# A change to a kernel

A Trainium2 kernel in raw Bass. Each change is traced through the code before it is run; then its result is given, and at the end why.

## The inputs

From the reference program:

~~~python
D_MODEL = 1024
BATCH = 1
SEQ = 256
DEPTH = 2
GRID_W = 64
CTX_LEN = 256
N_MIXERS = 3
N_MOD = 9
FFN_DIM = 2816
EPS = 1e-6
HYENA_ORDER = 2
HYENA_SHORT_K = 3
HYENA_EMB = 33
HYENA_BANDS = (HYENA_EMB - 1) // 2
HYENA_FILTER_HIDDEN = 64
HYENA_FAST_DECAY = 0.3
HYENA_SLOW_DECAY = 1.5
HYENA_DECAY_TARGET = 1e-2
SSM_INNER = 2 * D_MODEL
SSM_HEAD_DIM = 64
SSM_HEADS = SSM_INNER // SSM_HEAD_DIM
SSM_GROUPS = 8
HEADS_PER_GROUP = SSM_HEADS // SSM_GROUPS
SSM_STATE = 128
SSM_CONV_K = 3
SSM_CHUNK = 128
SSM_BC_DIM = SSM_GROUPS * SSM_STATE
SSM_CONV_DIM = SSM_INNER + 2 * SSM_BC_DIM
SSM_IN_DIM = SSM_INNER + SSM_CONV_DIM + 2 * SSM_HEADS
MLA_HEADS = 16
MLA_NOPE = 64
MLA_ROPE = 32
MLA_V = 64
MLA_Q_RANK = 768
MLA_KV_RANK = 256
MLA_QK = MLA_NOPE + MLA_ROPE
MLA_SCALE = MLA_QK ** -0.5
MLA_DOWN = MLA_Q_RANK + MLA_KV_RANK + MLA_ROPE
ROPE_AXIS = MLA_ROPE // 2
ROPE_BASE = 10000.0
Q_BLOCK = 128
N_HYENA = (DEPTH + N_MIXERS - 1) // N_MIXERS
N_MLA = DEPTH // N_MIXERS
~~~

The reference program's inputs, by name, type and shape:

~~~text
x: float32 [1, 256, 1024]
c: float32 [1, 1024]
ctx: float32 [1, 256, 1024]
c_ctx: float32 [1024]
ada_w: float32 [2, 1024, 9216]
ada_b: float32 [2, 9216]
ffn_in: float32 [2, 2, 1024, 5632]
ffn_out: float32 [2, 2, 2816, 1024]
hy_in_w: float32 [1, 1024, 3072]
hy_in_b: float32 [1, 3072]
hy_conv_w: float32 [1, 3, 3072]
hy_conv_b: float32 [1, 3072]
hy_pos_w1: float32 [1, 33, 64]
hy_pos_b1: float32 [1, 64]
hy_freq: float32 [1, 64]
hy_pos_w2: float32 [1, 64, 64]
hy_pos_b2: float32 [1, 64]
hy_pos_w3: float32 [1, 64, 4096]
hy_bias: float32 [1, 2, 1024]
hy_out_w: float32 [1, 1024, 1024]
hy_out_b: float32 [1, 1024]
mb_in_w: float32 [1, 1024, 6208]
mb_conv_w: float32 [1, 3, 4096]
mb_conv_b: float32 [1, 4096]
mb_dt_bias: float32 [1, 2, 32]
mb_A_log: float32 [1, 2, 32]
mb_D: float32 [1, 32]
mb_norm_w: float32 [1, 2048]
mb_out_w: float32 [1, 2048, 1024]
mla_w_down: float32 [0, 1024, 1056]
mla_q_norm: float32 [0, 768]
mla_w_uq: float32 [0, 768, 1536]
mla_kv_norm: float32 [0, 256]
mla_w_ukv: float32 [0, 256, 2048]
mla_w_o: float32 [0, 1024, 1024]
final_norm_w: float32 [1024]
~~~

## The kernel

This version passes the check below. Parts that the changes do not touch are left out, as marked.

~~~python
from contextlib import ExitStack, contextmanager
import concourse.bass as bass
from concourse import mybir
F32 = mybir.dt.float32
F32R = mybir.dt.float32r
ALU = mybir.AluOpType
ACT = mybir.ActivationFunctionType
AX = mybir.AxisListType
P = 128
D = 1024
DT = D // P
L = 256
NT = 2 * L
FFN = 2816
FT = FFN // P
INNER = 2048
IT = INNER // P
# ... lines 18 to 21 left out
CONVT = 32
MB_IN = 6208
EPS = 1e-6
CW = 2048
MODT = 9 * DT
# ... lines 27 to 45 left out
V_MB_CW = 272
V_MB_CB = 368
V_MB_NORM = 400
V_FINAL = 416
# ... lines 50 to 58 left out
        self.eng, self.sem, self.base, self.n = eng, sem, 0, 0
# ... lines 60 to 87 left out
        for name, add in (("w", w), ("q", q), ("h", h), ("gate", gate),
                          ("conv", conv), ("zf", zf), ("norm", norm)):
            plan[name] += add
def build(nc, t, out, kscr, afscr, cscr):
# ... lines 92 to 121 left out
    MBOUT = Place(plan, w=8, h=DT)
    plan_ffn("11")
    plan_norm("fin", 0)
    with ExitStack() as ctx:
        top = [16512]
        def at(name, shape, dt, offset):
            return nc.alloc_sbuf_tensor_at(name, shape, dt, offset=offset)
# ... lines 129 to 138 left out
        def sem(name):
            return ctx.enter_context(nc.semaphore(name))
        KB = 1024
        hT = sb("hT", [DT, NT])
        o_xh = room(16 * KB)
        o_xl = room(16 * KB)
        assert o_xl == o_xh + 16 * KB
        xhl = at("xhl", [P, 2, DT, NT], F32R, o_xh)
        xh, xl = xhl[:, 0], xhl[:, 1]
        xt = at("xt", [P, DT, NT], F32, o_xl)
# ... lines 149 to 156 stand in the diff
        dft = at("dft", [P, 1280], F32, big + 20 * KB)
        dfh = at("dfh", [P, 1280], F32R, big + 25 * KB)
        dfl = at("dfl", [P, 1280], F32R, big + 30 * KB)
        cst = at("cst", [2 * DT, P], F32, big + 35 * KB)
        scp = at("scp", [P, DT, 32], F32, big + 36 * KB)
        cT = at("cT", [P, 2 * DT], F32, big + 37 * KB)
        kev = at("kev", [P, 512], F32, big + 38 * KB)
        w3 = at("w3", [P, 2 * D], F32, big + 40 * KB)
        hpk = at("hpk", [P, HPK], F32, big + 48 * KB)
        decay = at("decay", [P, 2, D], F32, big + 56 * KB)
        feh = [at(f"feh{i}", [P, 2, 2, 512], F32R, o) for i, o in enumerate((o_xl, big + 64 * KB))]
        fel = [at(f"fel{i}", [P, 2, 2, 512], F32R, o) for i, o in enumerate((o_xl + 8 * KB, big + 72 * KB))]
        hsm = at("hsm", [P, 5, L], F32, big + 80 * KB)
        xb = at("xb", [P, 2, 24, L], F32, big)
# ... lines 171 to 178 stand in the diff
        mwh1 = at("mwh1", [P, CW], F32R, big + 32 * KB)
        o_raw = top[0]
        raw = [sb(f"raw{i}", [CW]) for i in range(2)]
        o_w = room(32 * KB)
        ada_k = raw + [at(f"ada_k{i}", [P, CW], F32, o) for i, o in enumerate(
            (o_w, o_w + 16 * KB, o_xh, o_xh + 8 * KB, o_w + 8 * KB, o_w + 24 * KB))]
        wh = [at(f"wh{i}", [P, CW], F32R, o_w + i * 8 * KB) for i in range(2)]
        wl = [at(f"wl{i}", [P, CW], F32R, o_w + (2 + i) * 8 * KB) for i in range(2)]
# ... lines 187 to 189 left out
        def core(name, cols, parts=P):
# ... lines 191 to 202 left out
        tt = [sb(f"tt{i}", [NT]) for i in range(4)]
# ... lines 204 to 206 left out
        pp = [sb(f"pp{i}", [NT]) for i in range(2)]
        csx = tt[0:2] + pp + [at(f"csx{i}", [P, 2 * L], F32, o_raw + (MBOUT.w + 1) % 2 * 8 * KB + 2 * i * KB)
                             for i in range(4)]
        tapv = pp + tt[2:4]
        ppn = pp + tt[0:2]
        inverse = at("inverse", [P, 4, P], F32, o_tt + 8 * KB)
        mirror = [at(f"mirror{i}", [P, 4, L], F32, big + (72 + 4 * i) * KB) for i in range(2)]
        odd = [at(f"odd{i}", [P, 4, P], F32, big + (80 + 2 * i) * KB) for i in range(2)]
# ... lines 215 to 227 left out
        mods = [sb(f"mods{i}", [MODT, 2]) for i in range(2)]
# ... lines 229 to 238 left out
        bank = [banks[i // 2][:, i % 2, :] for i in range(8)]
# ... lines 240 to 242 left out
        w_used = sem("w_used")
# ... lines 244 to 261 left out
        h_done = sem("h_done")
# ... lines 263 to 281 left out
        dve_own = sem("dve_own")
# ... lines 283 to 287 left out
        s_par = sem("s_par")
        s_set = sem("s_set")
        sc_done = sem("sc_done")
        hid_mm = sem("hid_mm")
        hid_arg = sem("hid_arg")
        hid_sin = sem("hid_sin")
# ... lines 294 to 299 stand in the diff
        spec_out = sem("spec_out")
        spec_st = [sem(f"spec_st{i}") for i in range(2)]
        spec_ld = sem("spec_ld")
        hy_ready = sem("hy_ready")
        hy_half = sem("hy_half")
        y_hi = sem("y_hi")
# ... lines 306 to 376 left out
        def _(sp):
# ... lines 378 to 395 left out
            def ada_stream(pl, order, src, cols, ada_pl, loads, pieces, every, bases):
                begin(pl)
                for j, chunk in enumerate(order):
# ... lines 399 to 403 left out
                    if j == 1:
                        if pl.w:
                            sp.wait_ge(w_used, pl.w)
# ... lines 407 to 431 left out
            for k in range(DT):
                if k == 2:
                    sp.dma_start(hT[:], rows(t["x_t"])).then_inc(s_x, 16)
# ... lines 435 to 461 left out
            sp.wait_ge(w_lo, MBOUT.w - 1)
# ... lines 463 to 465 left out
            sp.wait_ge(w_used, ZP.w + 8)
# ... lines 467 to 481 left out
            for j in range(1, DT):
                sp.wait_ge(w_lo, MBOUT.w - 1 + j)
# ... lines 484 to 498 left out
        def _(act):
            def split_hi(n, cols, r_slot, r_uses, w_free):
                act.wait_ge(raw_in[r_slot], r_uses * 16)
                if w_free is not None and w_free > 0:
                    act.wait_ge(w_used, w_free)
                return act.activation(wh[n % 2][:, 0:cols], raw[r_slot][:, 0:cols], ACT.Copy).then_inc(w_hi, 1)
# ... lines 505 to 508 left out
            def hi_tile(q, uses, dst, src=None):
                act.wait_ge(p_ready, uses)
                act.activation(dst, src if src is not None else pp[q % 2][:, :], ACT.Copy).then_inc(p_hi, 1)
            def root(key, n=NT):
# ... lines 513 to 515 left out
                act.activation(rs[:, 0:j], bank[7][:, 0:j], ACT.Sqrt, bias=eps[:, 0:1],
                               scale=1.0 / D).then_inc(rms_done, 1)
# ... lines 518 to 539 left out
            def ffn(key, layer, k0, ada, after, n=NT):
                pi, po = ffn_in[key], ffn_out[key]
# ... lines 542 to 547 left out
                def pair(i, last):
                    act.wait_ge(w_used, i * 2 + (pi.w + 1))
                    act.wait_ge(p_ready, i * 2 + pi.q)
                    if n == L:
                        for u in range(2):
                            act.activation(tt[2 + u][:, 0:n], bank[u][:, n:2 * n], ACT.Copy).then_inc(half_in, 1)
                        if last:
                            split_hi(po.w, OUT_COLS, po.raw % 2, po.raw // 2 + 1, po.w - 1)
                        else:
                            next_hi(pi, i, 0, 2, ahead=2)
                        for u in range(2):
                            act.wait_ge(half_sum, i * 2 + u + 1)
                            act.activation(tt[u][:, 0:n], tt[2 + u][:, 0:n], ACT.Silu).then_inc(gate_ready, 1)
                        act.wait_ge(w_used, i * 2 + (pi.w + 2))
                        for u in range(2):
                            act.activation(acc[:, u * n:u * n + n], bank[2 + u][:, n:2 * n], ACT.Copy).then_inc(half_in, 1)
                        if last:
                            next_hi(po, 0, 0, 4, OUT_COLS)
                        else:
                            next_hi(pi, i, 0, 2, ahead=3)
                    else:
                        for u in range(2):
                            act.activation(tt[u][:, 0:n], bank[u][:, 0:n], ACT.Silu).then_inc(gate_ready, 1)
                        if last:
                            split_hi(po.w, OUT_COLS, po.raw % 2, po.raw // 2 + 1, po.w - 1)
# ... lines 573 to 575 left out
                    for u in range(2):
                        hi_tile(pi.q + u, i * 2 + (pi.q + u + 1), gh[:, i * 2 + u, 0:n], pp[(pi.q + u) % 2][:, 0:n])
                for i in range(FT // 2):
                    pair(i, i == FT // 2 - 1)
                act.wait_ge(p_ready, pi.q + FT)
                if n == NT:
                    next_hi(po, 0, 0, 4, OUT_COLS)
                act.activation(rs[:, 8:9], eps[:], ACT.Sqrt)
                def mpair(i, last):
                    for um in range(2):
                        for half in range(2):
                            u = um * 2 + half
                            if not (last and um):
# ... lines 589 to 594 stand in the diff
                            act.activation(ost[:, m, :], hT[:, m, 0:L], ACT.Copy,
                                           scale=vecs[:, V_FINAL + m:V_FINAL + m + 1]).then_inc(fin_s, 1)
                        if key in FOLLOWS:
# ... lines 598 to 603 stand in the diff
                                         scale=mods[layer][:, DT * (k0 + 1) + k, g:g + 1])
                ins.then_inc(xs_done, 1)
            def square(pl, i, um, n):
                if n == NT and i * 2 + um == DT - 1:
                    act.wait_ge(h_lat, pl.h // DT)
                    act.wait_ge(acc_done, pl.h + DT - 2)
                    act.activation(tt[1][:, 0:L], hT[:, DT - 1, 0:L], ACT.Square).then_inc(sq_lat, 1)
                    act.wait_ge(h_done, pl.h + DT)
                    act.activation(tt[1][:, L:NT], hT[:, DT - 1, L:NT], ACT.Square).then_inc(sq_done, 1)
                    return
                act.wait_ge(h_done, i * 2 + (pl.h + um + 1))
                act.wait_ge(acc_done, i * 2 + (pl.h + um - 1))
                act.activation(tt[um][:, 0:n], hT[:, i * 2 + um, 0:n], ACT.Square).then_inc(sq_done, 1)
# ... lines 617 to 628 left out
            act.activation(rs[:, 17:18], eps[:], ACT.Copy).then_inc(z_free, 3)
            act.activation(rs[:, 18:19], eps[:], ACT.Copy).then_inc(cv_silu, 2)
            for layer in range(2):
                act.wait_ge(hid_arg, layer + 1)
                act.activation(hsm[:, 1 if layer == 0 else 4, :], hsm[:, 0, :], ACT.Sin).then_inc(hid_sin, 1)
            act.wait_ge(s_dft, 32)
            act.activation(dfh[:], dft[:], ACT.Copy).then_inc(dft_hi, 1)
            def squares(m0, m1):
                if m0 == 0:
                    act.wait_ge(s_x, 16)
                for m in range(m0, m1):
                    if m >= 2:
                        act.wait_ge(acc_done, m - 1)
                    act.activation(tt[m % 2][:], hT[:, m, :], ACT.Square).then_inc(sq_done, 1)
# ... lines 643 to 647 left out
            def spectra(unit, k0, k1):
                if unit > 1 and k0 == 0:
                    act.wait_ge(spec_st[unit % 2], 16)
                for kt in range(k0, k1):
                    x = unit * 5 + kt
                    act.wait_ge(spec_mm, x + 1)
                    act.activation(kst[unit % 2][:, kt, :], bank[4 + x % 2][:], ACT.Identity,
                                   scale=mask0 if kt == 2 else 1.0).then_inc(spec_out, 1)
# ... lines 656 to 691 left out
            def turned_hi(conv, j0, j1):
                for j in range(j0, j1):
                    act.wait_ge(vt_t, conv * 8 + j + 1)
                    act.activation(xh[:, TURN[j], :], bank[turn_bank(conv, j)][:], ACT.Copy).then_inc(vt_hi, 1)
            def hy_in_pair(i, last):
                for u in range(2):
# ... lines 698 to 704 left out
                    if last and u == 1:
# ... lines 706 to 708 left out
                        act.wait_ge(w_used, HYDFT.w - 1)
                        act.activation(wh[0][:, 0:1024], raw[0][:, 0:1024], ACT.Copy).then_inc(w_hi, 2)
                    elif i or u:
                        next_hi(HYIN, i, u, 2)
                    act.wait_ge(w_used, i * 2 + (HYIN.w + u + 1))
# ... lines 714 to 722 left out
            def odd_part(y):
# ... lines 724 to 726 left out
                act.activation(odd[y % 2][:].rearrange("p a n -> p (a n)"), bank[5][:], ACT.Copy).then_inc(odd_out, 1)
# ... lines 728 to 735 left out
            act.activation(wh[HYOUT.w % 2][:, 1024:CW], raw[HYOUT.raw % 2][:, 1024:CW], ACT.Copy).then_inc(out_hi, 1)
# ... lines 737 to 741 left out
            def y_high(k):
                act.wait_ge(inv_out, 7 if k < 4 else 8 + (k - 4) // 2)
                act.activation(xh[:, k, :], hyu[:, 8 + k, :], ACT.Copy).then_inc(y_hi, 1)
            for h in range(2):
                act.wait_ge(odd_mm, 8 + h)
                act.activation(odd[1][:, 2 * h:2 * h + 2, :].rearrange("p a n -> p (a n)"), bank[LAST_BACK[2 * h][0]][:, 0:L],
                               ACT.Copy).then_inc(odd_out, 1)
# ... lines 749 to 770 left out
            def conv_chunk(pl, j, split, dst, n, t0):
                u, first = j % 2, pl.conv - 3
                act.wait_ge(w_used, pl.w + j + 1)
                for s in range(2):
                    m = j * 2 + s
                    act.wait_ge(cv_silu, first + m + 1)
                    act.activation(tt[t0 + s][:, 0:n], bank[2 * u + s][:, 0:n], ACT.Identity,
                                   bias=vecs[:, V_MB_CB + first + m:V_MB_CB + first + m + 1],
                                   scale=vecs[:, V_MB_CW + CONVT + first + m:V_MB_CW + CONVT + first + m + 1]).then_inc(cv_in, 1)
                split()
                for s in range(2):
                    m = j * 2 + s
                    act.wait_ge(conv_free, pl.conv + m + 1)
                    act.activation(dst(m), tt[t0 + s][:, 0:n] if n == L else
                                   tt[t0 + s][:].rearrange("p (a n) -> p a n", a=2), ACT.Silu).then_inc(cv_silu, 1)
# ... lines 786 to 791 left out
            act.wait_ge(w_used, DTP.w + 1)
# ... lines 793 to 795 left out
            act.activation(tt[1][64:128, :], tt[0][64:128, :], ACT.Exp, scale=-1.0).then_inc(dt_e, 1)
# ... lines 797 to 800 left out
            for j in range(8):
                act.wait_ge(w_used, ZP.w + j + 1)
# ... lines 803 to 816 left out
            for b in range(4):
# ... lines 818 to 821 left out
                act.activation(btok[:, b // 2, (b % 2) * 512:(b % 2) * 512 + 512], bank[6 + b % 2][:],
                               ACT.Copy).then_inc(tb_out, 1)
            act.wait_ge(raw_in[MBOUT.raw % 2], 16 * (MBOUT.raw // 2 + 1))
            act.activation(mwh[:], raw[MBOUT.raw % 2][:], ACT.Copy).then_inc(w_hi, 1)
            def state_out(g):
                act.wait_ge(st_mm, g + 1)
                act.activation(ssb[:, :, g * 256:g * 256 + 256], bank[4 + g % 2][:].rearrange("p (a n) -> p a n", a=2),
                               ACT.Copy).then_inc(st_out, 1)
# ... lines 830 to 838 left out
            def d_x(g):
                act.wait_ge(tr_mm, 8 + 2 * (g // 2) + 2)
                for m in (2 * g, 2 * g + 1):
                    act.activation(xb[:, 0, m, :], xb[:, 0, m, :], ACT.Copy, scale=dcol[:, m:m + 1]).then_inc(dx_done, 1)
# ... lines 843 to 866 left out
            def group_roots(g0, g1):
                act.wait_ge(g_sum, g1)
                act.activation(rs[:, 2 * g0:2 * g1], group_sums(g0)[:, 2 * g0:2 * g1], ACT.Sqrt, bias=eps[:, 0:1],
                               scale=1.0 / L).then_inc(g_rms, 1)
            group_roots(0, GROUPS - 1)
            act.wait_ge(tr_mm, 8)
            act.wait_ge(raw_in[(MBOUT.raw + 1) % 2], 16 * ((MBOUT.raw + 1) // 2 + 1))
            act.activation(mwh1[:], raw[(MBOUT.raw + 1) % 2][:], ACT.Copy).then_inc(w_hi, 1)
            square_y(GROUPS)
            for g in range(GROUPS):
                act.wait_ge(p_ready, MBN.q + g + 1)
                act.activation(ynh[:, 2 * g:2 * g + 2, :].rearrange("p a n -> p (a n)"), ppn[g % 4][:],
                               ACT.Copy).then_inc(p_hi, 1)
                if g == 0:
                    group_roots(GROUPS - 1, GROUPS)
            act.wait_ge(head_mm, HEADS)
# ... lines 883 to 888 stand in the diff
                if j == 6:
                    chunk_hi(ffn_in["11"], 0)
            ffn("11", 1, 6, False, None, L)
            root("fin", L)
            out_v = out.rearrange("p (k n) -> p k n", k=DT)
            for c in (1, 3):
# ... lines 895 to 897 left out
        def _(dve):
            own = Chain(dve, dve_own)
            def split_lo(n_slot, count, cols, r_slot):
                dve.wait_ge(w_hi, count)
                dve.tensor_tensor(wl[n_slot][:, 0:cols], raw[r_slot][:, 0:cols],
                                  wh[n_slot][:, 0:cols].bitcast(F32), ALU.subtract).then_inc(w_lo, 1)
            def next_lo(pl, i, u, per, cols=CW):
                split_lo((pl.w + u + 1) % 2, i * per + (pl.w + u + 2), cols, (pl.raw + u + 1) % 2)
            def ada_weigh(n, pieces, c_ctx, bases, free=3):
                if bases:
                    dve.wait_ge(cb_in, 16 * bases)
                for i in range(2):
                    layer, m = ada_place(2 * n + i)
                    dve.wait_ge(ada_in[i], 16 * (n + 1))
                    half = 0.5 if m // DT in (2, 8) else 1.0
                    own(dve.scalar_tensor_tensor(banks[free][:].rearrange("p a n -> p (a n)"), pieces[i][:], half, cb0[:],
                                                 ALU.mult, ALU.mult, accum_out=mods[layer][:, m, 0:1]))
                    dve.scalar_tensor_tensor(pieces[i][:], pieces[i][:], half, c_ctx[:], ALU.mult, ALU.mult,
                                             accum_out=mods[layer][:, m, 1:2]).then_inc(ada_av, 1)
                layer, m = ada_place(2 * n)
                dve.wait_ge(ada_av, 2 * n + 2)
                x = mods[layer][:, m:m + 2, :]
                own(dve.tensor_tensor(x, x, vecs[:, V_ADA + MODT * layer + m:V_ADA + MODT * layer + m + 2].unsqueeze(2)
                                      .to_broadcast([P, 2, 2]), ALU.add))
# ... lines 922 to 930 left out
            def norm(key, layer, k0, w, n=NT):
# ... lines 932 to 944 left out
                def scaled(k):
                    if key in SCALED:
                        dve.wait_ge(xs_done, SCALED[key] * DT + k + 1)
                        if k == 0:
                            dve.tensor_tensor(xt[:, 0, 0:L], xs[:, 0, 0:L], bank[7][:, 0:L], ALU.mult).then_inc(xt_lat, 1)
                            dve.tensor_tensor(xt[:, 0, L:NT], xs[:, 0, L:NT], bank[7][:, L:NT], ALU.mult).then_inc(p_ready, 1)
# ... lines 951 to 953 left out
                    for g in range(n // L):
                        tok = slice(g * L, g * L + L)
                        ins = dve.scalar_tensor_tensor(xt[:, k, tok], hT[:, k, tok], m[:, DT * (k0 + 1) + k, g:g + 1],
# ... lines 957 to 960 left out
                def low(k, parts=range(n // L)):
# ... lines 962 to 965 left out
                    for g in parts:
                        tok = slice(g * L, g * L + L)
                        ins = dve.scalar_tensor_tensor(xl[:, k, tok], xt[:, k, tok], m[:, DT * k0 + k, g:g + 1],
                                                       xh[:, k, tok].bitcast(F32), ALU.add, ALU.subtract)
# ... lines 970 to 972 left out
                    low(0, (0,))
                    scaled(1)
                    low(0, (1,))
                for k in range(1 if halves else 0, DT):
                    if k + 1 < DT:
# ... lines 978 to 985 stand in the diff
                                                   mods[layer][:, i * 2 + (DT * k5 + um), w:w + 1], x,
                                                   ALU.mult, ALU.add)
                    if n == NT and i * 2 + um == DT - 1 and w == 0:
                        ins.then_inc(h_lat, 1)
                ins.then_inc(h_done, 1)
            def ffn(key, layer, k0, ada, after, n=NT):
                norm(key, layer, k0, ffn_in[key], n)
                pi, po = ffn_in[key], ffn_out[key]
                def gate_lo(i):
                    for u in range(2):
                        dve.wait_ge(p_hi, i * 2 + (pi.q + u + 1))
                        dve.tensor_tensor(gl[:, i * 2 + u, 0:n], pp[(pi.q + u) % 2][:, 0:n],
                                          gh[:, i * 2 + u, 0:n].bitcast(F32), ALU.subtract).then_inc(p_lo, 1)
                def pair(i, last):
                    if last:
                        split_lo((pi.w + 1) % 2, pi.w + FT, CW, (pi.raw + 1) % 2)
# ... lines 1002 to 1007 left out
                    if n == L:
                        dve.wait_ge(w_used, i * 2 + (pi.w + 1))
                        for u in range(2):
                            dve.wait_ge(half_in, i * 4 + u + 1)
                            dve.tensor_tensor(tt[2 + u][:, 0:n], tt[2 + u][:, 0:n], bank[u][:, 0:n], ALU.add).then_inc(half_sum, 1)
                    if last:
                        open_lo(po, OUT_COLS)
                    elif i:
                        next_lo(pi, i, 1, 2)
                    dve.wait_ge(w_used, i * 2 + (pi.w + 2))
                    if n == L:
                        for u in range(2):
                            dve.wait_ge(half_in, i * 4 + u + 3)
                            x = acc[:, u * n:u * n + n]
                            own.mark(dve.tensor_tensor(x, x, bank[2 + u][:, 0:n], ALU.add))
                        own.sync()
                    for u in range(2):
                        dve.wait_ge(gate_ready, i * 2 + (pi.gate + u + 1))
                        pp_free(i * 2 + (pi.q + u))
                        dve.tensor_tensor(pp[(pi.q + u) % 2][:, 0:n], tt[u][:, 0:n],
                                          acc[:, u * n:u * n + n] if n == L else bank[2 + u][:, 0:n],
                                          ALU.mult).then_inc(p_ready, 1)
                for i in range(FT // 2):
                    pair(i, i == FT // 2 - 1)
                if n == L:
                    next_lo(po, 0, 0, 4, OUT_COLS)
                gate_lo(FT // 2 - 1)
                def mpair(i, last):
                    for um in range(2):
                        for half in range(2):
                            u = um * 2 + half
                            if last and u == 3:
                                if after is not None:
                                    open_lo(after)
                            elif n == NT or i or u:
# ... lines 1043 to 1049 stand in the diff
                dve.wait_ge(k_used, DT)
                dve.tensor_copy(kev[:], bank[6][:]).then_inc(mods_in, 1)
                dve.wait_ge(k_turn, 1)
                dve.tensor_tensor(mods[0][:, 0:2 * DT, :].rearrange("p (g s) c -> p s g c", s=4),
                                  bank[7][:].rearrange("p (s g c) -> p s g c", s=4, g=4)[:, :, :, 0:2],
                                  vecs[:, V_ADA:V_ADA + 2 * DT].rearrange("p (g s) -> p s g", s=4).unsqueeze(3)
                                  .to_broadcast([P, 4, 4, 2]), ALU.add).then_inc(mods_out, 1)
# ... lines 1057 to 1064 left out
            dve.memset(rs[:, 21:22], 0.0).then_inc(h_done, DT)
# ... lines 1066 to 1068 left out
            def hidden(layer):
                arg, cyc, red = hsm[:, 2, :], hsm[:, 3, :], hsm[:, 0, :]
                dve.wait_ge(hid_mm, layer + 1)
                b = hpk[:, HPK - 3 + 2 * layer:HPK - 2 + 2 * layer]
                if layer:
                    dve.wait_ge(hid_sin, 1)
                own(dve.tensor_scalar(arg, bank[5][:, 0:L], b, hpk[:, HPK - 2:HPK - 1], ALU.add, ALU.mult))
                own(dve.tensor_scalar(cyc, arg, 0.15915494309189535, ROUND, ALU.mult, ALU.add))
                own(dve.tensor_scalar(cyc, cyc, ROUND, None, ALU.subtract))
                for part in TWO_PI:
                    own(dve.scalar_tensor_tensor(arg, cyc, -part, arg, ALU.mult, ALU.add))
# ... lines 1080 to 1142 left out
            def hy_in_pair(i, last):
                for u in range(2):
# ... lines 1145 to 1154 left out
                    for s in range(2):
# ... lines 1156 to 1164 left out
                        dve.scalar_tensor_tensor(dst[:, :, 0:L - 1], src[:, :, 1:L], tap(2), dst[:, :, 0:L - 1],
                                                 ALU.mult, ALU.add).then_inc(hy_ready, 1)
            dve.wait_ge(w_used, HYIN.w)
# ... lines 1168 to 1205 left out
            def y_low(k):
                dve.wait_ge(y_hi, k + 1)
                dve.tensor_tensor(xl[:, k, :], hyu[:, 8 + k, :], xh[:, k, :].bitcast(F32), ALU.subtract).then_inc(y_lo, 1)
# ... lines 1209 to 1230 left out
            for j in range(1, 5):
# ... lines 1232 to 1235 left out
                for um in range(2):
# ... lines 1237 to 1239 left out
                    else:
                        dve.wait_ge(w_used, HYOUT.w + j)
# ... lines 1242 to 1249 left out
                    ins.then_inc(h_done, 1)
# ... lines 1251 to 1253 left out
            def taps(pl, i, u, s, n, t0):
# ... lines 1255 to 1262 left out
                dve.scalar_tensor_tensor(dst[:, :, 0:L - 1], src[:, :, 1:L], tap(2), dst[:, :, 0:L - 1],
                                         ALU.mult, ALU.add).then_inc(conv_free, 1)
# ... lines 1265 to 1280 left out
            dve.wait_ge(w_used, DTP.w + 1)
# ... lines 1282 to 1357 left out
            def exponents(h):
# ... lines 1359 to 1364 left out
                dve.scalar_tensor_tensor(d_[:, P:2 * P], af[:, 0, P:L], tkd[:, 1, h:h + 1], af[:, 1, P:L],
                                         ALU.add, ALU.min).then_inc(d_done, 1)
# ... lines 1367 to 1386 left out
            for x in range(8):
                token_major(x)
                if x == 3:
                    dve.wait_ge(w_hi, MBOUT.w + 1)
                    dve.tensor_tensor(mwl[:], raw[MBOUT.raw % 2][:], mwh[:].bitcast(F32), ALU.subtract).then_inc(w_lo, 1)
# ... lines 1392 to 1427 left out
            def normed_low(g):
                dve.wait_ge(p_hi, MBN.q + g + 1)
                dve.tensor_tensor(ynl[:, 2 * g:2 * g + 2, :].rearrange("p a n -> p (a n)"), ppn[g % 4][:],
                                  ynh[:, 2 * g:2 * g + 2, :].rearrange("p a n -> p (a n)").bitcast(F32),
# ... lines 1432 to 1437 left out
                normed(g)
            dve.wait_ge(p_lo, MBN.q + GROUPS - 2)
            normed_low(GROUPS - 2)
            normed_low(GROUPS - 1)
            dve.wait_ge(w_hi, MBOUT.w + 2)
            dve.tensor_tensor(wl[(MBOUT.w + 1) % 2][:], raw[(MBOUT.raw + 1) % 2][:], mwh1[:].bitcast(F32),
# ... lines 1444 to 1450 stand in the diff
                if j == 6:
                    chunk_lo(ffn_in["11"], 0)
            ffn("11", 1, 6, False, None, L)
            invert_rms(norms["fin"], L)
            dve.wait_ge(rms_bc, norms["fin"].norm + 1)
# ... lines 1456 to 1461 left out
        def _(pool):
# ... lines 1463 to 1471 left out
            def add_square(pl, i, um, n):
                pool.wait_ge(sq_done, i * 2 + (pl.h + um + 1))
                pool.wait_ge(acc_done, i * 2 + (pl.h + um))
                pool.tensor_tensor(acc[:, 0:n], acc[:, 0:n], tt[um][:, 0:n], ALU.add).then_inc(acc_done, 1)
            def add_squares(pl, zeroed, n=NT):
                pool.wait_ge(acc_zero, zeroed)
                if pl.h == 0:
                    for i in range(DT // 2):
                        for um in range(2 if i < DT // 2 - 1 else 1):
# ... lines 1481 to 1483 left out
                            pool.tensor_tensor(acc[:, 0:n], acc[:, 0:n], tt[um][:, 0:n], ALU.add).then_inc(acc_done, 1)
# ... lines 1485 to 1488 left out
            def ffn(key, zeroed, n=NT):
                pi = ffn_in[key]
                pool.wait_ge(p_lo, pi.q + FT)
# ... lines 1492 to 1506 left out
            for x in range(8):
                if x > 1:
                    pool.wait_ge(inv_mm, x - 1)
                for o, n in enumerate(HALVES):
                    pool.wait_ge(cm_mul, x * 4 + o + 1)
                    pool.tensor_tensor(prod[x % 2][:, n, :], tt[2 * (o % 2)][:], tt[2 * (o % 2) + 1][:],
                                       ALU.subtract if n < 2 else ALU.add).then_inc(y_sum, 1)
            for k in range(1, 4):
                pool.wait_ge(y_hi, k + 1)
                pool.tensor_tensor(xl[:, k, :], hyu[:, 8 + k, :], xh[:, k, :].bitcast(F32), ALU.subtract).then_inc(y_lo_pool, 1)
# ... lines 1517 to 1529 left out
            for g in range(1, GROUPS - 2):
                pool.wait_ge(p_hi, MBN.q + g + 1)
                pool.tensor_tensor(ynl[:, 2 * g:2 * g + 2, :].rearrange("p a n -> p (a n)"), ppn[g % 4][:],
                                   ynh[:, 2 * g:2 * g + 2, :].rearrange("p a n -> p (a n)").bitcast(F32),
                                   ALU.subtract).then_inc(p_lo, 1)
            add_squares(MBOUT, 6, L)
            ffn("11", 7, n=L)
        @block.tensor
        def _(pe):
            def mm3(dst, wslot, lo, x_hi, x_lo, start, stop):
                h, l_ = wh[wslot][:, lo:lo + P], wl[wslot][:, lo:lo + P]
# ... lines 1541 to 1549 stand in the diff
                direct = key == "11"
                pe.wait_ge(acc_done, pl.h - (2 if direct else 1))
                for j in range(cols):
                    pe.matmul(bank[7][:, j:j + 1], acc[:, j * P:j * P + P], ones[:, 0:1], start=j == 0, stop=False)
                if direct:
                    pe.wait_ge(sq_done, pl.h - 1)
                    for j in range(cols):
                        ins = pe.matmul(bank[7][:, j:j + 1], tt[0][:, j * P:j * P + P], ones[:, 0:1], start=False, stop=False)
# ... lines 1558 to 1562 left out
                for j in range(cols):
                    if key in IN_HALVES and j == 2:
                        pe.wait_ge(sq_done, pl.h)
                    ins = pe.matmul(bank[7][:, j:j + 1], tt[1][:, j * P:j * P + P], ones[:, 0:1], start=False, stop=j == cols - 1)
# ... lines 1567 to 1569 left out
            def norm_spread(key, n=NT):
# ... lines 1571 to 1576 left out
            def keep_busy(key, w, count):
                unread = bank[4 if key == "01" else 2]
                for c in range(count):
                    pe.matmul(unread[:], wh[w.w % 2][:, c * P:c * P + P], wh[w.w % 2][:, 512:1024], start=True, stop=True)
            def norm(key, w=None, n=NT):
# ... lines 1582 to 1588 left out
            def first_pair(pl, q, n=NT, halves=0):
                def tiles(u, k):
# ... lines 1591 to 1596 left out
                    if k == DT - 1:
                        ins.then_inc(w_used, 1)
# ... lines 1599 to 1628 left out
            def two_tiles(wslot, banks, q, n=NT, halves=False, mixed=False):
                for k in range(DT):
# ... lines 1631 to 1636 left out
                    for s in range(2):
                        if halves:
                            ins = mm_pair(bank[banks + s], wslot, k * 256 + s * P, k)
                        else:
                            ins = mm3(bank[banks + s][:, 0:n], wslot, k * 256 + s * P, xh[:, k, 0:n], xl[:, k, 0:n],
                                      k == 0, k == DT - 1)
                ins.then_inc(w_used, 1)
            def ffn(key, n=NT):
                pi, po = ffn_in[key], ffn_out[key]
# ... lines 1646 to 1659 left out
                for i in range(FT // 2):
                    pair(i)
                def mpair(i, last):
                    for um in range(2):
                        pe.wait_ge(h_done, i * 2 + (po.h + um - 1))
                        for half in range(2):
                            u = um * 2 + half
                            n_ = po.w + u
                            pe.wait_ge(w_lo, i * 4 + (n_ + 1))
                            if u == 0:
                                pe.wait_ge(p_lo, pi.q + FT - 2)
                            for kk in range(11):
# ... lines 1672 to 1679 stand in the diff
            pe.wait_ge(s_fil, 16)
            def hidden(layer):
                if layer:
                    pe.wait_ge(hid_sin, 1)
                    pe.matmul(bank[5][:, 0:L], hpk[0:64, 384:512], hsm[0:64, 1, :], start=True, stop=True).then_inc(hid_mm, 1)
                else:
# ... lines 1686 to 1700 left out
            def spectra(unit, k0, k1):
                for kt in range(k0, k1):
# ... lines 1703 to 1706 left out
                    for k in range(2):
                        pe.wait_ge(p_lo, unit * 4 + 2 * k + eo + 1)
                        lo = k * 512 + kt * P if kt < 4 else 1024 + k * P
                        dst, x_hi, x_lo = bank[4 + x % 2][:], feh[unit % 2][:, eo, k, :], fel[unit % 2][:, eo, k, :]
                        pe.matmul(dst, dfh[:, lo:lo + P], x_hi, start=k == 0, stop=False)
                        pe.matmul(dst, dfh[:, lo:lo + P], x_lo, start=False, stop=False)
                        ins = pe.matmul(dst, dfl[:, lo:lo + P], x_hi, start=False, stop=k == 1)
# ... lines 1714 to 1771 left out
            def transform(conv, unit):
                x = conv * 4 + unit
                seg, half = unit // 2, unit % 2
# ... lines 1775 to 1818 left out
            pe.matmul(bank[0][:, 0:1], ones[:], ones[:, 0:1], start=True, stop=True).then_inc(w_used, 2)
            for j in range(4):
                pe.wait_ge(w_lo, HYOUT.w + j + 1)
                if j > 1:
                    pe.wait_ge(h_done, HYOUT.h + 2 * j - 2)
                if j < 3:
                    two_tiles((HYOUT.w + j) % 2, j % 2 * 2, 0, mixed=True)
                else:
                    for s in range(2):
# ... lines 1828 to 1830 left out
                        ins.then_inc(w_used if s else hy_half, 1)
# ... lines 1832 to 1850 left out
            ins.then_inc(w_used, 1)
# ... lines 1852 to 1984 left out
            def first_two(g):
                for k in (2 * g, 2 * g + 1):
                    h_, l_ = mwh[:, k * P:k * P + P], mwl[:, k * P:k * P + P]
                    pe.matmul(bank[4][:, 0:L], h_, ynh[:, k, :], start=k == 0, stop=False)
                    pe.matmul(bank[4][:, 0:L], h_, ynl[:, k, :], start=False, stop=False)
                    ins = pe.matmul(bank[4][:, 0:L], l_, ynh[:, k, :], start=False, stop=k == IT - 1)
                    h_ = mwh1[:, k * P:k * P + P]
                    pe.matmul(bank[5][:, 0:L], h_, ynh[:, k, :], start=k == 0, stop=False)
                    pe.matmul(bank[5][:, 0:L], h_, ynl[:, k, :], start=False, stop=False)
# ... lines 1994 to 1997 left out
            pe.wait_ge(w_lo, MBOUT.w + 1)
            pe.wait_ge(w_hi, MBOUT.w + 2)
            pe.wait_ge(h_done, MBOUT.h)
# ... lines 2001 to 2006 left out
            ins.then_inc(w_used, 1)
            pe.wait_ge(w_lo, MBOUT.w + 2)
            for k in range(IT):
                ins = pe.matmul(bank[5][:, 0:L], wl[(MBOUT.w + 1) % 2][:, k * P:k * P + P], ynh[:, k, :], start=False,
                                stop=k == IT - 1)
            ins.then_inc(w_used, 1)
            for j in range(2, DT):
# ... lines 2014 to 2020 stand in the diff
_INS = ['hy_pos_w3', 'hy_bias', 'mb_dt_bias', 'mb_A_log', 'mb_D']
def _constants():
    import math
    import numpy as np
    n = 2 * L
# ... lines 2026 to 2106 left out
~~~

## The check

Each version is built for the chip and then run in the instruction-level simulator with its race detector on. The run must end, and the outputs must be finite and agree with the reference within bounds. A version can fail by a data race, a semaphore race, a deadlock, NaN or inf, wrong values, a read of memory that it has not written, or a refusal by the build. The simulator fills memory that was never written with NaN and refuses most reads of bytes that still belong to an earlier tile.

## Change 1, to the kernel above

~~~diff
--- before.py
+++ after.py
@@ -149,8 +149,8 @@
         xs = at("xs", [P, DT, NT], F32, o_xh)
         xtok = at("xtok", [P, 2, 2, INNER], F32, o_xh)
         big = room(88 * KB)
-        gh = at("gh", [P, FT, NT], F32R, big)
-        gl = at("gl", [P, FT, NT], F32R, big + 44 * KB)
+        ghl = at("ghl", [P, 2, FT, NT], F32R, big)
+        gh, gl = ghl[:, 0], ghl[:, 1]
         ksb = at("ksb", [P, 4, 5, 512], F32, big)
         hyu = at("hyu", [P, 24, NT], F32, big + 40 * KB)
         kst = [at(f"kst{i}", [P, 5, 512], F32, big + 10 * i * KB) for i in range(2)]
@@ -171,8 +171,8 @@
         csb = at("csb", [P, 8, L], F32, big + 48 * KB)
         zsb = at("zsb", [P, IT, L], F32, big + 56 * KB)
         ssb = at("ssb", [P, 2, INNER], F32, big + 72 * KB)
-        ynh = at("ynh", [P, IT, L], F32R, big)
-        ynl = at("ynl", [P, IT, L], F32R, big + 56 * KB)
+        ynhl = at("ynhl", [P, 72, L], F32R, big)
+        ynh, ynl = ynhl[:, 0:IT, :], ynhl[:, 56:56 + IT, :]
         ost = at("ost", [P, DT, L], F32, o_xh)
         mwh = at("mwh", [P, CW], F32R, big + 40 * KB)
         mwl = at("mwl", [P, CW], F32R, big + 24 * KB)
@@ -294,6 +294,7 @@
         hid_odd = sem("hid_odd")
         xs_done = sem("xs_done")
         half_sum = sem("half_sum")
+        out_half = sem("out_half")
         half_in = sem("half_in")
         fil_mm = sem("fil_mm")
         spec_mm = sem("spec_mm")
@@ -589,6 +590,8 @@
                                 next_hi(po, i, u, 4, OUT_COLS, ahead=2)
                             elif half == 0 and after is not None:
                                 split_hi(after.w, CW, after.raw % 2, after.raw // 2 + 1, after.w - 1)
+                        if n == L and not (last and um):
+                            low_half(1, k0 + 2, i * 2 + um, i * 4 + (po.w + 2 * um + 2))
                         square(po, i, um, n)
                         if key == "11":
                             m = i * 2 + um
@@ -598,6 +601,10 @@
                             scaled_ahead(i * 2 + um, *FOLLOWS[key][1:])
                 for i in range(DT // 2):
                     mpair(i, i == DT // 2 - 1)
+            def low_half(layer, k5, m, chunk_done):
+                act.wait_ge(w_used, chunk_done)
+                act.activation(tt[2 + m % 2][:, 0:L], bank[4 + m % 2][:, L:2 * L], ACT.Copy,
+                               scale=mods[layer][:, DT * k5 + m, 0:1]).then_inc(out_half, 1)
             def scaled_ahead(k, layer, k0):
                 for g in range(2):
                     ins = act.activation(xs[:, k, g * L:g * L + L], hT[:, k, g * L:g * L + L], ACT.Copy,
@@ -883,6 +890,8 @@
             r = MBOUT.raw + 2
             split_hi(MBOUT.w + 2, CW, r % 2, r // 2 + 1, None)
             for j in range(DT):
+                if 1 < j < DT - 1:
+                    low_half(1, 5, j, MBOUT.w + j + 1)
                 if 1 <= j < 6:
                     chunk_hi(MBOUT, j + 2)
                 square(MBOUT, j // 2, j % 2, L)
@@ -978,8 +987,15 @@
                         scaled(k + 1)
                     low(k)
                 second_lo()
-            def residual(pl, layer, k5, i, um, n, chunk_done):
+            def residual(pl, layer, k5, i, um, n, chunk_done, half=0):
                 dve.wait_ge(w_used, chunk_done)
+                if half:
+                    dve.wait_ge(out_half, half)
+                    x = hT[:, i * 2 + um, 0:L]
+                    own(dve.scalar_tensor_tensor(x, bank[4 + um][:, 0:L], mods[layer][:, i * 2 + (DT * k5 + um), 0:1], x,
+                                                 ALU.mult, ALU.add))
+                    dve.tensor_tensor(x, x, tt[2 + um][:, 0:L], ALU.add).then_inc(h_done, 1)
+                    return
                 for w in range(n // L):
                     x = hT[:, i * 2 + um, w * L:w * L + L]
                     ins = dve.scalar_tensor_tensor(x, bank[4 + um][:, w * L:w * L + L],
@@ -1043,7 +1059,8 @@
                                 next_lo(po, i, u, 4, OUT_COLS)
                             if ada and half == 0:
                                 ada_weigh(ada_out_ffn[key].load + 2 * i + um, ada_rawo, cb1o, 0 if i or um else C_BASES[key] + 1, 1)
-                        residual(po, layer, k0 + 2, i, um, n, i * 4 + (po.w + 2 * um + 2))
+                        residual(po, layer, k0 + 2, i, um, n, i * 4 + (po.w + 2 * um + 2),
+                                 5 + i * 2 + um + 1 if n == L and not (last and um) else 0)
                 for i in range(DT // 2):
                     mpair(i, i == DT // 2 - 1)
             def take_mods():
@@ -1444,7 +1461,7 @@
                               ALU.subtract).then_inc(w_lo, 1)
             chunk_lo(MBOUT, 2)
             for j in range(DT):
-                residual(MBOUT, 1, 5, j // 2, j % 2, L, MBOUT.w + j + 1)
+                residual(MBOUT, 1, 5, j // 2, j % 2, L, MBOUT.w + j + 1, j - 1 if 1 < j < DT - 1 else 0)
                 if 1 <= j < 6:
                     dve.wait_ge(w_used, MBOUT.w + j + 1)
                     chunk_lo(MBOUT, j + 2)
@@ -1541,9 +1558,11 @@
                 pe.matmul(dst, h, x_hi, start=start, stop=False)
                 pe.matmul(dst, h, x_lo, start=False, stop=False)
                 return pe.matmul(dst, l_, x_hi, start=False, stop=stop)
+            def mm_half(b, wslot, lo, x_hi_lo, x_hi, start, stop):
+                pe.matmul(b[:, 0:2 * L], wh[wslot][:, lo:lo + P], x_hi_lo, start=start, stop=False)
+                return pe.matmul(b[:, 0:L], wl[wslot][:, lo:lo + P], x_hi, start=False, stop=stop)
             def mm_pair(b, wslot, lo, k):
-                pe.matmul(b[:, 0:2 * L], wh[wslot][:, lo:lo + P], xhl[:, :, k, 0:L], start=k == 0, stop=False)
-                return pe.matmul(b[:, 0:L], wl[wslot][:, lo:lo + P], xh[:, k, 0:L], start=False, stop=k == DT - 1)
+                return mm_half(b, wslot, lo, xhl[:, :, k, 0:L], xh[:, k, 0:L], k == 0, k == DT - 1)
             def norm_sums(key, n=NT):
                 pl = norms[key]
                 cols = n // P
@@ -1672,8 +1691,12 @@
                                 k = half * 11 + kk
                                 if k == FT - 2 and um == 0:
                                     pe.wait_ge(p_lo, pi.q + FT)
-                                ins = mm3(bank[4 + um][:, 0:n], n_ % 2, kk * P, gh[:, k, 0:n], gl[:, k, 0:n],
-                                          k == 0, k == FT - 1)
+                                if n == L and not (last and um):
+                                    ins = mm_half(bank[4 + um], n_ % 2, kk * P, ghl[:, :, k, 0:L], gh[:, k, 0:L],
+                                                  k == 0, k == FT - 1)
+                                else:
+                                    ins = mm3(bank[4 + um][:, 0:n], n_ % 2, kk * P, gh[:, k, 0:n], gl[:, k, 0:n],
+                                              k == 0, k == FT - 1)
                             ins.then_inc(w_used, 1)
                 for i in range(DT // 2):
                     mpair(i, i == DT // 2 - 1)
@@ -2014,7 +2037,12 @@
                 pe.wait_ge(w_lo, MBOUT.w + j + 1)
                 pe.wait_ge(h_done, MBOUT.h + j - 1)
                 for k in range(IT):
-                    ins = mm3(bank[4 + j % 2][:, 0:L], (MBOUT.w + j) % 2, k * P, ynh[:, k, :], ynl[:, k, :], k == 0, k == IT - 1)
+                    if j < DT - 1:
+                        ins = mm_half(bank[4 + j % 2], (MBOUT.w + j) % 2, k * P, ynhl[:, k:k + 57:56, :], ynh[:, k, :],
+                                      k == 0, k == IT - 1)
+                    else:
+                        ins = mm3(bank[4 + j % 2][:, 0:L], (MBOUT.w + j) % 2, k * P, ynh[:, k, :], ynl[:, k, :],
+                                  k == 0, k == IT - 1)
                 ins.then_inc(w_used, 1)
             ffn("11", n=L)
             norm("fin", n=L)
~~~

### Trace

1. Hunks in order.
- `gh`, `gl` become views of `ghl` [P, 2, FT, NT] at `big`.
- `ynh`, `ynl` become views of `ynhl` [P, 72, L] at `big`, rows 0:16 and 56:72.
- New semaphore `out_half`.
- ScalarE `ffn.mpair` calls `low_half` before `square` when `n == L`, except for the last tile.
- New `low_half`: reads `bank[4 + m % 2][:, L:2L]`, writes `tt[2 + m % 2]`, increments `out_half`.
- ScalarE MBOUT loop calls `low_half` for j = 2..6.
- VectorE `residual` gains a `half` branch: waits on `out_half`, two ops on `hT`.
- Its two call sites pass the `out_half` count.
- TensorE gains `mm_half`; `mm_pair` calls it.
- TensorE FFN "11" output and MBOUT j = 2..6 use `mm_half` on banks 4 and 5.

2. Addresses. One half of `ghl` is 22 × 512 × 4 = 45056 bytes = 44 KB, so `gl` stays at `big + 44 KB`, and the total is the 88 KB of `room`. A row of `ynhl` is 256 × 4 = 1 KB, so row 56 is `big + 56 KB`, where `ynl` stood. No space grows. `ynhl` spans `mwl` (24 KB) and `mwh`, but its rows 16..55 are never addressed.

3. Who writes under the new names? ScalarE writes `gh[:, i*2+u, 0:n]` and VectorE writes `gl[...]`, both now views of `ghl`. `ghl[:, :, k, 0:L]` reads just columns 0:256 of both halves, which are the written ones. `ynhl[:, k:k + 57:56, :]` gives rows 0 and 56 for k = 0, and rows 15 and 71 for k = 15 (stop 72, inside the shape). These are `ynh[:, k]` and `ynl[:, k]`, written for g = 0..7. The later-dimension steps are 11264 and 14336 elements, under the 32768 at which the Trainium skill's "SBUF — State Buffer" says the 16-bit step field overflows, and both stay inside the partition's row.

4. PSUM accumulation. The first matmul writes columns 0:512, one full bank, with `start` at k = 0. The second adds into 0:256. The sum hi·hi + lo·hi lies in the left half and hi·lo in the right. The `stop` flag falls only on the second matmul, as in `mm_pair`; the Trainium skill's "PSUM — Partial Sum Buffer" states that the last-matmul flag has no effect. For j = 7 `mm3` starts afresh in 0:256 and the stale right half is unread.

5. Counts of `out_half`. MBOUT: j = 2..6 increments to 1..5, and VectorE waits `j - 1` = 1..5. FFN "11": m = 0..6 increments to 6..12, and VectorE waits `5 + i*2 + um + 1` = 6 at m = 0, 9 at m = 3, 12 at m = 6; m = 7 passes 0. Only "11" is seen with `n == L`. One engine increments, so each value names one instruction.

6. Does ScalarE read a bank while VectorE reads it? VectorE waits `out_half` before reading `bank[4 + um][:, 0:L]`, so ScalarE's read of the same bank is complete. VectorE's next tile uses the other bank. ScalarE's read at m + 2 waits on `w_used` of a TensorE group that itself waited for `h_done` of m. That closes it.

7. Does TensorE overwrite the bank early? MBOUT j waits `h_done >= MBOUT.h + j - 1`, which is residual j − 2 complete, the last user of that bank; that residual waited on `out_half`. FFN waits `i*2 + po.h + um - 1`, again tile m − 2. `h_done` sits on the second VectorE op, which `own` places after the PSUM-reading op (the body of `Chain` is left out; it is used this way throughout). For j = 2, `low_half` waits `w_used >= MBOUT.w + 3`, the same value as the residual.

8. Write of `tt[2 + m % 2]` after VectorE's read at m − 2. ScalarE waits `w_used` for tile m; TensorE began tile m after `h_done` of m − 2, which is on the instruction that reads `tt`. Ordered through the chain.

9. Earlier users of `tt[2:4]` at MBOUT j = 2. `ppn = pp + tt[0:2]`, so the normed tiles do not use them. `csx` uses `tt[0:2]` too. `square_y` is left out. The write at j = 2 follows `w_used >= MBOUT.w + 3`, and TensorE's MBOUT matmuls consume `ynh`/`ynl` for all groups, so the mixer's work feeding them is finished.

10. Handover to FFN "11" `pair`. ScalarE writes `tt[2 + u]` after `w_used >= pi.w + 1`. The last MBOUT read of `tt[2]` is residual j = 6, of `tt[3]` j = 5. The FFN's first matmuls need `xh`/`xl` from the norm of the finished `hT`, after `square` waited `h_done` for all eight tiles. Ordered. The earlier ScalarE write in `low_half` was completed before, by `out_half`.

11. Handover from `pair` to `mpair`. In the last pair VectorE adds into `tt[2 + u]` and increments `half_sum`; ScalarE's Silu reads it and increments `gate_ready`; VectorE waits that, gives `p_ready`, then `p_hi`, `p_lo`. TensorE waits `p_lo >= pi.q + FT` at k = 20, um = 0, before the `w_used` increment `po.w + 2` that `low_half` waits on at m = 0. So the Silu read is complete before the write. After m = 6, lines 1456 to 1461 (final norm) are left out; they follow the norm chain through `h_done`.

12. Deadlock? ScalarE order in MBOUT for j = 2: `low_half(2)`, `chunk_hi(MBOUT, 4)`, `square(2)`. TensorE j = 2 needs `w_lo >= MBOUT.w + 3` from `chunk_lo(MBOUT, 2)`, before the loop, and `h_done` of j = 0, a plain residual. TensorE j = 3 needs the chunk split at j = 1 on both engines, before either engine reaches tile 2. j = 6: chunk 6 was split at j = 4, chunk 7 at j = 5. `low_half(j)` precedes `square(j)`, which waits the residual that waits `out_half`: the order is right. In FFN, `next_hi(..., ahead=2)` at u = 1 prepares chunk 3, needing the slot of chunk 1; the body of `next_hi` is left out. Chunk 1's low part comes from `next_lo(po, 0, 0, ...)` before `gate_lo`. VectorE at u = 1 waits `w_hi` for chunk 2, issued by ScalarE at u = 0, and then enters the residual; ScalarE reaches `low_half(0)` once `w_used >= po.w + 2`. At tile 1 VectorE needs chunks 3 and 4, both issued by ScalarE before `low_half(1)`. No cycle appears.

13. Values and operands. `low_half` scales by `mods[1][:, DT*k5 + m, 0:1]`, the same column as the residual: k5 = 5 for MBOUT, `k0 + 2` = 8 for FFN, index at most 70 of 72. So x + mod·left + mod·right equals the earlier sum up to rounding. An `ACT.Copy` with a pointer scale already occurs in `scaled_ahead`, and a ScalarE PSUM read is legal. Were `mods[1]` rows 40..47 and 64..71 visible to ScalarE? VectorE writes them in earlier phases, and ScalarE has since waited on VectorE semaphores such as `p_ready`; the exact `ada_weigh` schedule is left out. `low_half` is defined after `ffn` but before any call. Both SBUF inputs of the new add start at partition 0.

14. Weighing. No fault was followed to a failure. The riskiest new access is ScalarE's read of banks 4 and 5 beside VectorE and TensorE, closed by `dve.wait_ge(out_half, half)` and the `h_done` waits on TensorE; next is the reuse of `tt[2:4]`, closed by the `w_used` chain. The version is expected to pass.

Verdict before the run: it passes the check (chance of passing: 85 in 100).

### Result

The version passed the check.

## Why change 1 passed

A near version failed with a data race:

~~~text
PsumBankConflict: PSUM bank conflict (core 0): Activation READ(banks2) and the earlier DVE READ(banks2) both use PSUM bank 4, partitions 0-31, and nothing orders them: the earlier instruction is DVE instruction #1376 and engine Activation is only synchronized with DVE instructions through #1374.
[cut]
~~~

From that version to this one:

~~~diff
--- before.py
+++ after.py
@@ -991,8 +991,8 @@
                 dve.wait_ge(w_used, chunk_done)
                 if half:
+                    dve.wait_ge(out_half, half)
                     x = hT[:, i * 2 + um, 0:L]
                     own(dve.scalar_tensor_tensor(x, bank[4 + um][:, 0:L], mods[layer][:, i * 2 + (DT * k5 + um), 0:1], x,
                                                  ALU.mult, ALU.add))
-                    dve.wait_ge(out_half, half)
                     dve.tensor_tensor(x, x, tt[2 + um][:, 0:L], ALU.add).then_inc(h_done, 1)
                     return
~~~

The change spreads each output tile of MBOUT `j = 2..6` and of FFN "11" `m = 0..6` across one PSUM bank. `mm_half` leaves hi·hi + lo·hi in columns `0:L` and hi·lo in `L:2 * L`. ScalarE's `low_half` reads `bank[4 + m % 2][:, L:2 * L]`, while VectorE's `residual` reads `bank[4 + um][:, 0:L]`. Both are released by the same `w_used` value, so that wait alone lets them start together.

The deciding rule is in the Trainium skill's "PSUM — Partial Sum Buffer": two engines on one bank and quadrant at once collide, reads against reads included, even on disjoint columns. The message agrees with it.

The line that keeps it right is `dve.wait_ge(out_half, half)`, placed ahead of the `scalar_tensor_tensor` that reads the bank. `out_half` is incremented by the ScalarE copy itself, so VectorE reads only after that copy completes.

The near version put this wait after the bank read, guarding only the add of `tt[2 + um]`. Its message names an Activation read and a DVE read of PSUM bank 4 with nothing ordering them. The pair is likely `low_half` and the `half` branch at `j = 2` of MBOUT, the first such tile, on bank 4. Before the change, the printed `residual` was the only printed reader of these tiles. The version was not run on a chip.

The trace in hindsight. Step 6 decided it, and step 14 named the same line, `dve.wait_ge(out_half, half)`. Step 13's "index at most 70 of 72" recounts correctly: `low_half` reads at most `8 * 8 + 6` = 70. Step 7 is too wide in "that residual waited on `out_half`": for j = 2 and 3 it is residual 0 or 1, which passes `half` 0 and has no `low_half` beside it, so the ordering holds there too. The `out_half` counts of step 5 (1..5, then 6..12) recount correctly. Steps 7, 9, 11, 12 and 13 rested on left-out lines: `Chain`, `square_y`, the final norm, `next_hi` and the `ada_weigh` schedule. The pass settles those doubts for the simulator's check only.

To carry over. When a change makes a second engine read part of a PSUM bank that another engine also reads, check that a semaphore wait stands before the instruction that touches the bank, not only before the one that uses the copied data. Disjoint columns and read-only access do not remove the collision.
